# A change to a kernel

A Trainium2 kernel in raw Bass. Each change is traced through the code before it is run; then its result is given, and at the end why.

## The inputs

From the reference program:

~~~python
D_MODEL = 1024
BATCH = 1
SEQ = 256
DEPTH = 1
PLE_DIM = 256
HEAD_DIM = 64
A_Q_HEADS = 8
A_KV_HEADS = 2
A_GROUP = A_Q_HEADS // A_KV_HEADS
A_WINDOW = 128
B_HEADS = 8
B_PATTERNS = ((128, 1), (512, 4), (2048, 16))
N_HEADS_TOTAL = A_Q_HEADS + B_HEADS
A_Q = A_Q_HEADS * HEAD_DIM
A_KV = A_KV_HEADS * HEAD_DIM
B_W = B_HEADS * HEAD_DIM
D_IN = A_Q + 2 * A_KV + 3 * B_W
D_MIX = A_Q + B_W
D_FF = 2816
NUM_BUCKETS = 32
MAX_DISTANCE = 2048
BLOCK = 128
EPS = 1e-6
NEG_INF = -1e30
DEPTH_2 = 2
CTX_LEN = 256
GRID_W = 64
N_HEADS = 8
N_KV_HEADS = 2
KV_GROUP = N_HEADS // N_KV_HEADS
HEAD_DIM_2 = 128
ATTN_WIDTH = N_HEADS * HEAD_DIM_2
KV_WIDTH = N_KV_HEADS * HEAD_DIM_2
ROPE_AXIS_DIM = HEAD_DIM_2 // 2
ROPE_THETA = 10000.0
Q_BLOCK = 128
HYENA_WIDTH = D_MODEL // 2
HYENA_PROJ = 3 * HYENA_WIDTH
SHORT_CONV = 3
FILTER_EMB = 33
FILTER_BANDS = (FILTER_EMB - 1) // 2
FILTER_HIDDEN = 64
FILTER_OUT_GAIN = 0.05
DECAY_TARGET = 1e-2
FAST_DECAY_PCT = 0.3
SLOW_DECAY_PCT = 1.5
def setup_inputs(seed=0):
    out = dict(first_inputs(seed))
    for name, value in second_inputs(seed + 1).items():
        if name != "x":
            out[name + "_2"] = value
    return out
def setup_inputs(seed=0):
    import zlib
    import numpy as np
    out = dict(_drawn_inputs(seed))
    spreads = {}
    factors = {'sinks': 8.0,
     'ffn2_post_g': 3.675,
     'ple_pre_g': 4.846,
     'ctx_2': 3.844,
     'b_mod_2': 4.042,
     'q_norm_2': 8.0,
     'k_norm_2': 8.0,
     'conv_b_2': 8.0,
     'filt_freq_2': 3.848}
    for name, (base, spread) in spreads.items():
        noise = np.random.default_rng([zlib.crc32(name.encode()), seed]).standard_normal(out[name].shape)
        drawn = base * np.exp(spread * noise) if base else spread * noise
        out[name] = jnp.asarray(drawn.astype(out[name].dtype))
    for name, factor in factors.items():
        out[name] = (out[name] * factor).astype(out[name].dtype)
    return out
~~~

## The kernel

This version passes the check below. Parts that the changes do not touch are left out, as marked.

~~~python
from contextlib import ExitStack
import numpy as np
import concourse.bass as bass
from concourse import mybir
F32 = mybir.dt.float32
F32R = mybir.dt.float32r
ALU = mybir.AluOpType
ACT = mybir.ActivationFunctionType
AX = mybir.AxisListType
P = 128
D = 1024
KT = D // P
TX = 256
TB = 2 * TX
# ... lines 15 to 99 left out
FIRST_GAIN = "ffn1_pre_g"
def par_loads(g):
    return sum(at[0] == g for n, at in PAR_AT.items() if n != FIRST_GAIN) * (2 if g == 3 else 1)
# ... lines 103 to 190 left out
def two_blocks_kernel(nc, d):
    with ExitStack() as ctx:
        sems = {}
        def S(name):
            if name not in sems:
                sems[name] = ctx.enter_context(nc.semaphore(name))
            return sems[name]
# ... lines 198 to 204 left out
        X = at("X", [P, KT, TB], 0)
# ... lines 206 to 209 left out
        AHI1, ALO1 = AHL1[:, 0, 0:KT, :], AHL1[:, 1, 0:KT, :]
# ... lines 211 to 289 left out
        GM = sm("GM", [P, 2, 2, 8, 2])
# ... lines 291 to 297 left out
        PS = ctx.enter_context(nc.psum_tensor("PS", [P, 8, 512], F32))
        bias_rows = nc.dram_tensor("bias_rows", (16, 384), F32).ap()
        spectrum_rows = nc.dram_tensor("spectrum_rows", (P, 8, TX), F32).ap()
        def par(name, first=0, n=1):
            g, row, rows = PAR_AT[name]
            return PAR[:, g, row + first:row + first + n]
# ... lines 304 to 402 left out
        def _(sp):
# ... lines 404 to 444 left out
            def gate_up(stage, w, layer=None):
                view = w.rearrange("(k p) (t n) -> p k t n", p=P, t=2)
                def body(i, j, c):
                    load(i, c, view[:, :, :, bass.ds(lin(i, 3 * P, j * P), P)],
                         lambda r: r.rearrange("p (k t n) -> p k t n", k=KT, t=2), lambda ap, t: ap[:, :, t, :])
                    if layer == 0 and i is None and j == 2:
                        for name in PAR_AT:
                            if PAR_AT[name][0] == 0 and name != FIRST_GAIN:
# ... lines 453 to 548 left out
        def _(pool):
# ... lines 550 to 573 left out
            def tap_weights(layer):
                pool.wait_ge(S(("filter", "late")[layer]), FILTER_LOADS)
                for r, op in enumerate((ALU.add, ALU.subtract)):
                    pool.tensor_tensor(FWS[layer][:, r, :], FW4[layer][:, 0:HW], FW4[layer][:, HW:2 * HW], op).then_inc(S("f_w"), 1)
            def x_update(u, ks=range(KT)):
                for k in ks:
                    pool.wait_ge(S("xt"), KT * u + k + 1)
                    pool.tensor_tensor(X[:, k, 0:TX], X[:, k, 0:TX], TU[:, k, :], ALU.add).then_inc(S("xu"), 1)
            def ctx_over_rms(inst):
                pool.wait_ge(S("n_rtc"), inst + 1)
                for k in range(KT):
                    pool.tensor_tensor(SQ2[:, k, TX:TB], X[:, k, TX:TB], RT[:, TX:TB], ALU.mult).then_inc(S("xrc"), 1)
# ... lines 586 to 600 left out
            for layer in range(2):
# ... lines 602 to 604 left out
                for g in range(GROUPS[layer]):
                    front = HY[:, 8:12, TX * g:TX * g + P]
                    back = HY[:, 8:12, TX * g + P:TX * g + TX][:, :, ::-1]
                    for r, op in enumerate((ALU.add, ALU.subtract)):
# ... lines 609 to 626 left out
        def _(act):
# ... lines 628 to 643 left out
            def context_squares():
                act.wait_ge(S("c_ev"), 4)
                act.wait_ge(S("a_pv"), 4)
                for k in (0, 4):
                    act.activation(CSQ[:, k:k + 4, :], X[:, k:k + 4, TX:TB], ACT.Square).then_inc(S("xmc"), 4)
            def context_std():
                act.wait_ge(S("n_bcc"), 1)
                act.activation(CROOT, PS[:, 4, 0:64], ACT.Sqrt, scale=1.0 / D, bias=EPSC[:, 0:1]).then_inc(S("n_rtc"), 1)
            def context_his(ks):
                for k in ks:
                    act.wait_ge(S("xrc"), k + 1)
                    act.activation(AHI2[:, k, 1, :], CX[:, k, :], ACT.Identity, bias=MOD[:, 0, k, 1:2]).then_inc(S("ctx_hi"), 1)
# ... lines 656 to 676 left out
                        context_his(range(4 * (j - 7), 4 * (j - 7) + 4))
                    if inst == 1 and j in (4, 6, 8):
                        filter_sine(0, j // 2 - 2)
                steps(act, stage, body, tail=2)
            def norm_std(n_norm, t):
                act.wait_ge(S("n_ss"), n_norm + 1)
                if n_norm in ROW_BANK:
                    act.activation(grouped(n_norm, t), PS[:, STAT_BANK[n_norm], 0:32 * t], ACT.Sqrt, scale=1.0 / D, bias=EPSC[:, 0:1])\
                       .then_inc(S("n_std"), 1)
                else:
                    act.activation(RT[:, 0:P * t], stat_row(n_norm, t), ACT.Sqrt, scale=1.0 / D, bias=EPSC[:, 0:1])\
                       .then_inc(S("n_std"), 1)
            def root_table():
                act.wait_ge(S("const"), 5)
                act.activation(UNUSED[:, :], EPSC[:, 0:1], ACT.Sqrt)
            def context_row(n_norm):
                act.wait_ge(S("n_bcc"), CTX_DONE[n_norm] + 1)
                act.activation(RT[:, TX:TB], PS[:, CTX_BANK[n_norm], 0:TX], ACT.Copy).then_inc(S("n_rtc"), 1)
            def squares(src, dst, ready, ks=range(KT)):
                for k in ks:
                    ready(k)
                    act.activation(dst(k), src(k), ACT.Square).then_inc(S("n_sq"), 1)
            def gained(name, ready):
                for k in range(KT):
                    ready(k)
                    act.activation(AHI1[:, k, :], X[:, k, 0:TX], ACT.Identity, scale=par(name, k)).then_inc(S("act_hi"), 1)
                for k in range(0, KT, 4):
                    act.activation(SQ1[:, k:k + 4, :], X[:, k:k + 4, 0:TX], ACT.Square).then_inc(S("n_sq"), 4)
            def silus1(stage, inst, pre):
                def low_part(i, j, c):
                    act.wait_ge(S("pe_done"), lin(i, 3, c + 1))
                    if inst or j >= RING:
                        act.wait_ge(S("h"), lin(i, 3, FT * inst + j - RING + 1))
                    act.activation(GU[:, j % RING, :, :], ringw(j)[:, :, TX:TB], ACT.Copy).then_inc(S("gu_lo"), 1)
                def body(i, j, c):
                    if i is None and j == FT - 1:
                        first_hidden(inst, HB1, SHI1, TX)
                    if i is None and j == 0:
                        split_w(i, c + AHEAD)
                    if i is not None or j != 1:
                        low_part(i, j, c)
                        if i is not None or j < FT - 1:
                            split_w(i, c + AHEAD + 1)
                    if i is None and j == 0:
                        low_part(i, 1, c + 1)
                        split_w(i, c + AHEAD + 2)
                        norm_std(pre, 2)
                    act.wait_ge(S("gu"), lin(i, 3, FT * inst + j + 1))
                    act.activation(GU[:, j % RING, 0, :], GU[:, j % RING, 0, :], ACT.Silu).then_inc(S("sil"), 1)
                    if inst == 0 and i is None and j == 2:
                        act.wait_ge(S("par_ev"), 3)
                        act.wait_ge(S("const"), 2)
                        for v, name in enumerate(("c_2", "c_ctx_2")):
                            act.activation(SC[:, 4:].rearrange("p (k n) -> p k n", n=32)[:, :, v], par(name, 0, 8), ACT.Silu)\
                               .then_inc(S("sc"), 1)
                    if inst == 0 and i is None and j == 3:
                        act.wait_ge(S("p_ev"), 1)
                        act.activation(PHI[:, :, :], P32[:, :, :], ACT.Copy).then_inc(S("p_hi"), 1)
                steps(act, stage, body, tail=1, least=6)
            act.dma_start(IDENT[:, :], d["ident"]).then_inc(S("in_x"), 16)
            act.dma_start(GS[0:KT, 0, :], d[FIRST_GAIN].rearrange("a n -> (a n)").rearrange("(r n) -> r n", n=P)).then_inc(S("in_x"), 16)
            def x_out(b):
                act.wait_ge(S("tr_x"), b + 1)
                if b:
                    act.wait_ge(S("x_ev"), b)
# ... lines 742 to 765 stand in the diff
                f = f"ffn{inst + 1}"
                silus1(f + "_gu", inst, pre)
                down(f + "_dn", inst, HB1, SHI1, TX)
                for ks in (range(6), range(6, KT)):
                    if ks[0]:
                        root_table()
                    squares(lambda k: acc(k, TX), lambda k: SQ1[:, k, :], lambda k: acc_ready(act, f + "_dn", inst, k, TX), ks)
                norm_std(post, 2)
                if inst == 1:
                    break
                gained("attn_pre_g", lambda k: act.wait_ge(S("xu"), k + 1))
                def project(i, j, c):
                    if j == 0:
                        split_w(i, c + AHEAD)
                    if j < 8:
                        split_w(i, c + AHEAD + 1)
                    if j == 0:
                        norm_std(2, 2)
                steps(act, "b1_in", project)
                def keys_out(g):
                    act.wait_ge(S("a_tr"), g + 1)
                    if g >= 2:
                        act.wait_ge(S("a_pv"), g - 1)
                    act.activation(PT1[g % 2][:, :, :].rearrange("p h n -> p (h n)"), PS[:, 3:6, :].rearrange("p a n -> p (a n)"), ACT.Copy)\
                       .then_inc(S("a_pt"), 1)
                def mixed_hi(g):
                    act.wait_ge(S("a_pv"), g + 1)
                    act.activation(AHI1[:, 2 * g:2 * g + 2, :], PS[:, MIX_BANK[g], :].rearrange("p (t n) -> p t n", t=2), ACT.Copy)\
                       .then_inc(S("act_hi"), 2)
                def values_out():
                    for b in range(3):
                        act.wait_ge(S("vt_tr"), b + 1)
                        n = 4 if b < 2 else 2
                        act.activation(VT1[:, 4 * b:4 * b + n, :], PS[:, 3 + b, 0:n * P].rearrange("p (a n) -> p a n", n=P), ACT.Copy)\
                           .then_inc(S("vt_ev"), 1)
                for g in range(4):
                    s = g % 3
                    act.wait_ge(S("a_nm"), g + 1)
                    for b in range(8):
                        src = SB1[g][:, b, :] if b < 4 else SB0[g][:, b - 4, :]
                        act.activation(src, src, ACT.Exp, bias=NM1[:, s, b:b + 1], accum_out=SMX1[:, s, b:b + 1])\
                           .then_inc(S("a_ex"), 1)
                    if g < 2:
                        act.wait_ge(S("a_se0"), g + 1)
                        act.activation(SE[:, g, :], SE[:, g, :], ACT.Exp).then_inc(S("a_sink"), 1)
                    if g == 0:
                        values_out()
                mixed_hi(0)
                keys_out(2)
                mixed_hi(1)
                keys_out(3)
                mixed_hi(2)
                mixed_hi(3)
                act.wait_ge(S("mod_used"), GU_MODS + 17)
                root_table()
                for part in range(2):
                    for j in (range(3), range(3, 4))[part]:
                        split_w(None, FIRST["b1_out"] + j + AHEAD)
# ... lines 824 to 863 left out
            def modulated(n_norm, inst, which, shift, t, ready, squared=0):
                n = P * t
                squares(lambda k: X[:, k, 0:n], lambda k: SQ2[:, k, 0:n], ready, range(squared, KT))
                norm_std(n_norm, t)
                for k in range(KT):
                    act.wait_ge(S("xm"), KT * inst + k + 1)
                    act.activation(AHI2[:, k, 0, :], SQ2[:, k, 0:TX], ACT.Identity, bias=mod_tile(shift, k, 0))\
                       .then_inc(S("act_hi"), 1)
# ... lines 872 to 875 left out
            def ctx_modulated(inst, which, shift, ks=range(KT)):
                for k in ks:
                    act.wait_ge(S("xrc"), KT * inst + k + 1)
                    act.activation(SQ2[:, k, TX:TB], SQ2[:, k, TX:TB], ACT.Identity,
                                   scale=GM[:, layer, which, k, 1:2], bias=mod_tile(shift, k, 1)).then_inc(S("xmc"), 1)
# ... lines 881 to 886 left out
            for layer in range(2):
# ... lines 888 to 894 left out
                def query_pair(pair):
# ... lines 896 to 901 left out
                    act.activation(q2, q2, ACT.Identity, scale=par("q_norm_2", layer)).then_inc(S("h_gain"), 1)
                def hyena_tiles(q, m0):
                    if layer == 0 and m0 < HT:
                        act.wait_ge(S("y_tr"), 2)
                    for t in range(2):
                        m = m0 + t
                        act.activation(HY[:, m, 0:nt], win_out(layer, q)[:, t, :], ACT.Identity,
                                       scale=par("conv_w_2", 36 * layer + 12 + m), bias=par("conv_b_2", 12 * layer + m))\
# ... lines 910 to 916 left out
                def key_roots():
                    act.wait_ge(S("h_ss"), 6 * layer + 1)
                    act.activation(key_root(layer), PS[:, 7, 0:TX], ACT.Sqrt, scale=1.0 / DH2, bias=EPSC[:, 0:1])\
# ... lines 920 to 950 left out
                def exps(u):
# ... lines 952 to 954 left out
                    for t in range(2):
# ... lines 956 to 958 left out
                        act.activation(PB[:, s, t, 0:n], src, ACT.Exp, scale=RC[:, col:col + 1],
# ... lines 960 to 1063 left out
                def out_squares(ks):
                    squares(lambda k: X[:, k, 0:nt], lambda k: SQ2[:, k, 0:nt], updated, ks)
                def gained_hi(k):
                    updated(k)
                    act.activation(A2HI[:, k, 0:TX], X[:, k, 0:TX], ACT.Identity, scale=GM[:, 1, 1, k, 0:1]).then_inc(S("act_hi"), 1)
                out_squares(range(4))
                if layer == 1:
                    act.activation(A2HI[:, :, TX:WIDE], MOD[:, 1, 24:32, 0:1].broadcast_to([P, KT, 2]), ACT.Copy).then_inc(S("act_hi"), 1)
# ... lines 1072 to 1074 left out
                if layer == 1:
# ... lines 1076 to 1083 left out
                    for k in range(KT):
                        act.wait_ge(S("xm"), KT * 3 + k + 1)
                        act.activation(AHI2[:, k, 0, :], SQ2[:, k, 0:TX], ACT.Identity, bias=mod_tile(24, k, 0)).then_inc(S("act_hi"), 1)
# ... lines 1087 to 1120 left out
            squares(lambda k: X[:, k, 0:TX], lambda k: SQ1[:, k, :], lambda k: act.wait_ge(S("xd"), 2 * KT + k + 1))
            act.wait_ge(S("n_ss"), 13)
            act.activation(STD[:, 0:2], PS[:, 6, 0:2], ACT.Sqrt, scale=1.0 / D, bias=EPSC[:, 0:1]).then_inc(S("n_std"), 1)
            act.wait_ge(S("n_rt"), 13)
            act.wait_ge(S("out_tr"), 2)
            for a in range(2):
                act.activation(OUTS[:, 1, 512 * a:512 * a + 512], PS[:, OUT_BANK[1][a], :], ACT.Identity, scale=STD[:, 3:4])\
                   .then_inc(S("out_ev1"), 1)
        @block.vector
        def _(dve):
            def split_w(i, c):
# ... lines 1132 to 1134 left out
                dve.tensor_tensor(WLO[:, c % RING, :], RAW[:, c % RING, :], WHI[:, c % RING, :].bitcast(F32), ALU.subtract)\
                   .then_inc(S("lo_done"), 1)
            def split_h(i, inst, j, hb, shi, slo, n):
                dve.wait_ge(S("hs_hi"), lin(i, 3, FT // 2 * inst + j + 1))
                dve.tensor_tensor(slo[:, j % RING, :, 0:n], hb[:, bass.ds(lin(i, 6, 2 * j), 2), 0:n],
                                  shi[:, j % RING, :, 0:n].bitcast(F32), ALU.subtract).then_inc(S("hs_lo"), 1)
# ... lines 1141 to 1155 left out
            def context_scaled(ks):
                dve.wait_ge(S("n_bcc"), 2)
                for k in ks:
                    dve.scalar_tensor_tensor(out=CX[:, k, :], in0=X[:, k, TX:TB], scalar=GM[:, 0, 0, k, 1:2],
                                             in1=PS[:, 5, 0:TX], op0=ALU.mult, op1=ALU.mult).then_inc(S("xrc"), 1)
            def context_los(ks):
                for k in ks:
                    dve.wait_ge(S("ctx_hi"), k + 1)
                    dve.scalar_tensor_tensor(out=ALO2[:, k, 1, :], in0=CX[:, k, :], scalar=MOD[:, 0, k, 1:2],
                                             in1=AHI2[:, k, 1, :].bitcast(F32), op0=ALU.add, op1=ALU.subtract)                       .then_inc(S("ctx_lo"), 1)
# ... lines 1166 to 1188 left out
            def gain_columns(layer, w):
                first, name = ((8, "norm_mix_2"), (32, "norm_ffn_2"))[w]
                dve.scalar_tensor_tensor(out=GM[:, layer, w, :, :], in0=MOD[:, layer, first:first + 8, :], scalar=1.0,
                                         in1=over_tokens(par(name, 8 * layer, 8), 2), op0=ALU.add, op1=ALU.mult)
# ... lines 1193 to 1231 left out
                    if inst == 1 and j in (3, 5, 7):
                        network(0, j // 2 - 1)
                    if inst == 1 and j >= 9:
                        decay(0, j - 9)
                    if inst == 1 and i is None and j == 2:
                        mod_columns()
                    if inst == 1 and j == 4:
                        dve.wait_ge(S("mod_ev"), MAIN // 4)
                        gain_columns(0, 0)
                        gain_columns(0, 1)
                        dve.wait_ge(S("n_rtc"), 1)
                        dve.reciprocal(CROOT, CROOT).then_inc(S("n_rt2"), 1)
                    if inst == 1 and j in (6, 7):
                        context_scaled(range(4 * (j - 6), 4 * (j - 6) + 4))
                    if inst == 1 and j in (8, 9):
                        context_los(range(4 * (j - 8), 4 * (j - 8) + 4))
                steps(dve, stage, body, tail=2)
            def norm_row(n_norm, t, between=None):
                dve.wait_ge(S("n_std"), n_norm + 1)
                if n_norm in ROW_BANK:
                    dve.reciprocal(grouped_half(n_norm, 0), grouped_half(n_norm, 0)).then_inc(S("n_rt"), 1)
                    if t == 4:
                        dve.reciprocal(grouped_half(n_norm, 1), grouped_half(n_norm, 1)).then_inc(S("n_rt2"), 1)
                    if between:
                        between()
                    dve.wait_ge(S("n_bc"), ROWS_DONE[n_norm])
                    if n_norm in COPIED:
                        dve.tensor_copy(RT[:, 0:TX], PS[:, ROW_BANK[n_norm], 0:TX]).then_inc(S("n_copy"), 1)
                        dve.wait_ge(S("n_copy"), COPIED.index(n_norm) + 1)
                    return
                dve.reciprocal(RT[:, 0:P * t], RT[:, 0:P * t]).then_inc(S("n_rt"), 1)
                dve.wait_ge(S("n_rt"), n_norm + 1)
            def gained_lo(inst, name, ks=range(KT)):
                for k in ks:
                    dve.wait_ge(S("act_hi"), KT * inst + k + 1)
                    dve.scalar_tensor_tensor(out=ALO1[:, k, :], in0=X[:, k, 0:TX], scalar=par(name, k),
                                             in1=AHI1[:, k, :].bitcast(F32), op0=ALU.mult, op1=ALU.subtract)\
                       .then_inc(S("act_lo"), 1)
            def branch(src, gain, n_norm, inst=None, name=None):
                for k in range(KT):
                    dve.scalar_tensor_tensor(out=TU[:, k, :], in0=src(k), scalar=gain(k), in1=rms_row(n_norm),
                                             op0=ALU.mult, op1=ALU.mult).then_inc(S("xt"), 1)
                    if name and k >= 3:
                        gained_lo(inst, name, [k - 3])
                if name:
                    gained_lo(inst, name, range(KT - 3, KT))
            dve.memset(GS[:, 3, :], 0.0).then_inc(S("const"), 1)
            dve.memset(SC[:, :], 0.0).then_inc(S("const"), 1)
            dve.memset(ONES[:, :], 1.0).then_inc(S("const"), 1)
            dve.memset(EPSC[:, 0:1], EPS).then_inc(S("const"), 1)
            dve.memset(EPSC[:, 1:2], EPS * DH2).then_inc(S("const"), 1)
            def x_out(b):
                dve.wait_ge(S("tr_x"), b + 1)
                dve.wait_ge(S("x_ev"), b)
                dve.tensor_copy(X[:, 2 * b:2 * b + 2, 0:TX], PS[:, b, :].rearrange("p (t n) -> p t n", t=2)).then_inc(S("x_ev"), 1)
            def split_half(c, part):
                dve.wait_ge(S("hi_done"), 2 * c + part + 1)
                a = CH // 2 * part
                dve.tensor_tensor(WLO[:, c, a:a + CH // 2], RAW[:, c, a:a + CH // 2], WHI[:, c, a:a + CH // 2].bitcast(F32), ALU.subtract)\
# ... lines 1291 to 1305 stand in the diff
                for n, g in enumerate((0, 2, 1, 3)):
                    first = KT if g == 0 else 0
                    dve.tensor_copy(PAR[:, g, first:PAR_USED[g]], PS[:, 7, n * P + first:n * P + PAR_USED[g]]).then_inc(S("par_ev"), 1)
            def embedding_rows():
                dve.wait_ge(S("tr_par"), 3)
                dve.tensor_copy(P32[:, :, :], PS[:, 6, :].rearrange("p (t n) -> p t n", t=2)).then_inc(S("p_ev"), 1)
                dve.wait_ge(S("in_bias"), 64)
                dve.wait_ge(S("tr_par"), 4)
                dve.scalar_tensor_tensor(out=EXT[:, :], in0=PS[0:16, 7, 0:384], scalar=DH1 ** 0.5, in1=MASK[:, :], op0=ALU.mult, op1=ALU.add)\
                   .then_inc(S("ext_ev"), 1)
                dve.wait_ge(S("p_hi"), 1)
                dve.tensor_tensor(PLO[:, :, :], P32[:, :, :], PHI[:, :, :].bitcast(F32), ALU.subtract).then_inc(S("p_lo"), 1)
                dve.wait_ge(S("par_ev"), 5)
                dve.tensor_scalar(HG[:, 0, :], par("ffn1_post_g", 0, 8), 0.5, None, ALU.mult).then_inc(S("hg"), 1)
                dve.tensor_scalar(HG[:, 1, :], par("ffn2_post_g", 0, 8), 0.5, None, ALU.mult).then_inc(S("hg"), 1)
                dve.wait_ge(S("in_bias"), 64)
                dve.tensor_scalar(SINK[:, 1, :], SINK[:, 0, :], -1.0, None, ALU.mult).then_inc(S("hg"), 1)
                dve.memset(SEL[:, 0:7], 0.0)
                dve.memset(SEL[:, 7:8], 1.0)
                dve.memset(SEL[:, 8:39], 0.0)
            def context(part):
                for b in range(2 * part, 2 * part + 2):
                    dve.wait_ge(S("tr_c"), b + 1)
                    dve.tensor_copy(X[:, 2 * b:2 * b + 2, TX:TB], PS[:, 6 + b % 2, :].rearrange("p (t n) -> p t n", t=2))\
                       .then_inc(S("c_ev"), 1)
            for inst, (pre, post) in enumerate(((0, 1), (4, 5))):
                f = f"ffn{inst + 1}"
                def both_parts(i, j):
                    dve.wait_ge(S("gu_lo"), lin(i, 3, FT * inst + j + 1))
                    dve.tensor_tensor(GU[:, j % RING, :, :], ringw(j)[:, :, 0:TX], GU[:, j % RING, :, :], ALU.add).then_inc(S("gu_sum"), 1)
                def hidden1(i, j, c):
                    if i is None and j == FT - 1:
                        first_hidden(inst, HB1, SHI1, SLO1, TX)
                    if i is None and j == 0:
                        split_w(i, c + AHEAD)
                    if i is not None or j != 1:
                        both_parts(i, j)
                    if i is None and j == 0:
                        split_w(i, c + AHEAD + 1)
                        both_parts(i, 1)
                        split_w(i, c + AHEAD + 2)
                        norm_row(pre, 2)
                        if inst == 0:
                            later_parameters()
                    dve.wait_ge(S("gu_sum"), lin(i, 3, FT * inst + j + 1))
                    dve.tensor_tensor(GU[:, j % RING, :, :], GU[:, j % RING, :, :], over_tiles(RT[:, 0:TX], 2), ALU.mult)\
                       .then_inc(S("gu"), 1)
                    if i is not None or 1 < j < FT - 1:
                        split_w(i, c + AHEAD + 1)
                    dve.wait_ge(S("sil"), lin(i, 3, FT * inst + j + 1))
                    dve.tensor_tensor(HB1[:, bass.ds(lin(i, 3, j), 1), :], GU[:, j % RING, 0:1, :], GU[:, j % RING, 1:2, :],
                                      ALU.mult).then_inc(S("h"), 1)
                    if inst == 0 and i is None and 3 <= j < 8:
                        if j == 3:
                            embedding_rows()
                        elif j in (5, 7):
                            context(j // 2 - 2)
                steps(dve, f + "_gu", hidden1, tail=1, least=9)
                down(f + "_dn", inst, HB1, SHI1, SLO1, TX)
# ... lines 1365 to 1397 left out
                def score_maxima(g):
# ... lines 1399 to 1409 left out
                    dve.tensor_tensor(SE[:, s, :].rearrange("p (t h) -> p t h", t=2), NM1[:, s, :].rearrange("p (t h) -> p t h", t=2),
                                      sinks, ALU.subtract).then_inc(S("a_se0"), 1)
# ... lines 1412 to 1424 left out
                def mixed_lo(g):
                    dve.wait_ge(S("act_hi"), 2 * KT + 2 * g + 2)
                    dve.tensor_tensor(ALO1[:, 2 * g:2 * g + 2, :], PS[:, MIX_BANK[g], :].rearrange("p (t n) -> p t n", t=2),
                                      AHI1[:, 2 * g:2 * g + 2, :].bitcast(F32), ALU.subtract).then_inc(S("act_lo"), 2)
# ... lines 1429 to 1448 left out
                for j in range(4):
# ... lines 1450 to 1452 left out
                    dve.tensor_tensor(FB[:, 2 * j:2 * j + 2, :], ring1(j), over_tokens(par("b_out", 2 * j, 2), TX), ALU.add)\
# ... lines 1454 to 1456 left out
                branch(lambda k: FB[:, k, :], lambda k: par("attn_post_g", k), 3, 3, "ffn2_pre_g")
            c = FIRST["ple_gate"] + 1
            dve.wait_ge(S("hi_done"), split_parts(c))
            for a in (0, CH // 2):
                dve.tensor_tensor(WLO[:, c % RING, a:a + CH // 2], RAW[:, c % RING, a:a + CH // 2],
                                  WHI[:, c % RING, a:a + CH // 2].bitcast(F32), ALU.subtract).then_inc(S("lo_done"), 1)
# ... lines 1463 to 1484 left out
            for k in range(KT):
                dve.scalar_tensor_tensor(out=TU[:, k, :], in0=FB[:, k, :], scalar=par("ple_post_g", k), in1=rms_row(7),
                                         op0=ALU.mult, op1=ALU.mult).then_inc(S("xt"), 1)
                if k in X_SHARED:
                    dve.wait_ge(S("xt"), 3 * KT + k + 1)
                    dve.tensor_tensor(X[:, k, 0:TX], X[:, k, 0:TX], TU[:, k, :], ALU.add).then_inc(S("xv"), 1)
            split_w(None, FIRST["ple_gate"] + 3 + AHEAD)
            def modulated(n_norm, inst, a_inst, which, shift, t, extra=0, between=None):
                halves = t // 2
                norm_row(n_norm, t, between)
                def low(k):
                    dve.wait_ge(S("act_hi"), KT * a_inst + extra + k + 1)
                    dve.scalar_tensor_tensor(out=ALO2[:, k, 0, :], in0=SQ2[:, k, 0:TX], scalar=MOD[:, layer, shift + k, 0:1],
                                             in1=AHI2[:, k, 0, :].bitcast(F32), op0=ALU.add, op1=ALU.subtract)\
                       .then_inc(S("act_lo"), 1)
                for k in range(KT):
                    dve.scalar_tensor_tensor(out=SQ2[:, k, 0:TX], in0=X[:, k, 0:TX], scalar=GM[:, layer, which, k, 0:1],
# ... lines 1502 to 1508 left out
            def ctx_low(inst, ks=range(KT)):
                for k in ks:
                    dve.wait_ge(S("ctx_hi"), KT * inst + k + 1)
                    dve.tensor_tensor(ALO2[:, k, 1, :], SQ2[:, k, TX:TB], AHI2[:, k, 1, :].bitcast(F32), ALU.subtract)\
                       .then_inc(S("ctx_lo"), 1)
            for layer in range(2):
# ... lines 1515 to 1519 left out
                def keys():
                    dve.wait_ge(S("h_krow"), layer + 1)
                    for kv in range(2):
                        dve.scalar_tensor_tensor(out=QKV[:, 8 + kv, :], in0=QKV[:, 8 + kv, :], scalar=par("k_norm_2", layer),
# ... lines 1524 to 1543 left out
                def tapped(q, m0):
                    n = HY_TURN[layer][q]
                    dve.wait_ge(S("hy_mid"), 12 * layer + 2 * n + 2)
                    for t in range(2):
# ... lines 1548 to 1550 left out
                        dve.scalar_tensor_tensor(out=y3[:, :, 1:TX], in0=u3[:, :, 0:TX - 1], scalar=par("conv_w_2", 36 * layer + m),
                                                 in1=y3[:, :, 1:TX], op0=ALU.mult, op1=ALU.add).then_inc(S("hy_taps"), 1)
                        dve.wait_ge(S("hy_taps"), turn + 1)
                        dve.scalar_tensor_tensor(out=y3[:, :, 0:TX - 1], in0=u3[:, :, 1:TX],
                                                 scalar=par("conv_w_2", 36 * layer + 24 + m), in1=y3[:, :, 0:TX - 1],
# ... lines 1556 to 1559 left out
                def spectra(y):
# ... lines 1561 to 1574 left out
                    dve.tensor_tensor(YS[:, h, 0:2, :], YT1[:, :, :], YT2[:, :, :], ALU.subtract).then_inc(S("y_mul"), 1)
# ... lines 1576 to 1580 left out
                def convolved(y):
# ... lines 1582 to 1587 left out
                    dve.tensor_tensor(out[:, :, P:TX][:, :, ::-1], even, ODD[:, :, :], ALU.subtract)\
# ... lines 1589 to 1591 left out
                def gated_lo():
                    for m in range(HT):
                        dve.wait_ge(S("hh_hi"), HT * layer + m + 1)
                        dve.tensor_tensor(HLO[:, m, 0:nt], HY[:, 8 + m, 0:nt], HHI[:, m, 0:nt].bitcast(F32), ALU.subtract)\
# ... lines 1596 to 1606 left out
                def keys_lo():
                    dve.wait_ge(S("qk_hi"), split_count(layer, -1))
                    dve.tensor_tensor(QKLO[:, 8:10, :], QKV[:, 8:10, :], KHI[:, :, :].bitcast(F32), ALU.subtract).then_inc(S("qk_lo"), 1)
                def queries_lo(b):
                    heads, tokens = query_block(b)
                    dve.wait_ge(S("qk_hi"), split_count(layer, b))
                    dve.tensor_tensor(QKLO[:, heads, tokens], QKV[:, heads, tokens], QHI[b % 4][:, :, :].bitcast(F32), ALU.subtract)\
                       .then_inc(S("qk_lo"), 1)
                def maxima(u):
# ... lines 1616 to 1619 left out
                    dve.tensor_reduce(NM[:, s, 2:4], src, AX.X, ALU.max, negate=True).then_inc(S("b_nm"), 1)
# ... lines 1621 to 1717 left out
                for k in range(KT):
                    dve.wait_ge(S("a2_hi"), KT * layer + k + 1)
                    dve.tensor_tensor(A2LO[:, k, 0:nt], QKV[:, k, 0:nt], A2HI[:, k, 0:nt].bitcast(F32), ALU.subtract)\
                       .then_inc(S("a2_lo"), 1)
                split_w(None, FIRST[f"oh{layer}"] + 1 + AHEAD)
                def merged_lo(ks):
                    for k in ks:
                        dve.wait_ge(S("mg_hi"), KT * layer + k + 1)
                        dve.tensor_tensor(ALO2[:, k, 0:nt // TX, :], in_halves(MG[:, k, 0:nt]), AHI2[:, k, 0:nt // TX, :].bitcast(F32), ALU.subtract)\
# ... lines 1727 to 1760 left out
                def gated_update(src, m, gate, sem):
                    for v in range(nt // TX):
                        g = slice(TX * v, TX * v + TX)
                        dve.scalar_tensor_tensor(out=X[:, m, g], in0=src[:, g], scalar=MOD[:, layer, gate + m, v:v + 1],
                                                 in1=X[:, m, g], op0=ALU.mult, op1=ALU.add).then_inc(S(sem), 1)
                def gained_low(ks):
                    if ks[0] == 0:
                        dve.wait_ge(S("act_hi"), 8 * KT + 1)
                        dve.tensor_tensor(A2LO[:, :, TX:WIDE], MOD[:, 1, 24:32, 0:1].broadcast_to([P, KT, 2]),
                                          A2HI[:, :, TX:WIDE].bitcast(F32), ALU.subtract).then_inc(S("act_lo"), 1)
                    for k in ks:
                        dve.wait_ge(S("act_hi"), 8 * KT + 1 + k + 1)
                        dve.scalar_tensor_tensor(out=A2LO[:, k, 0:TX], in0=X[:, k, 0:TX], scalar=GM[:, 1, 1, k, 0:1],
                                                 in1=A2HI[:, k, 0:TX].bitcast(F32), op0=ALU.mult, op1=ALU.subtract)\
                           .then_inc(S("act_lo"), 1)
# ... lines 1776 to 1831 left out
                for m in range(KT):
                    acc_ready(dve, f"dn{layer}", inst, m, nt)
                    gated_update(acc(m, nt), m, 40, "xd")
                    if layer == 1 and m % 2:
                        for k in (m - 1, m):
                            dve.wait_ge(S("xd"), 2 * KT + k + 1)
                            dve.tensor_scalar(YF[:, k, :], X[:, k, 0:TX], par("norm_final_2", k), None, ALU.mult).then_inc(S("yf"), 1)
# ... lines 1839 to 1848 left out
        def _(pe):
# ... lines 1850 to 2090 left out
            def norm_rows(n_norm):
                for v in range(n_stat(n_norm) // 2):
                    if v == 0:
                        pe.wait_ge(S("n_rt"), n_norm + 1)
                    else:
                        pe.wait_ge(S("n_rt2"), CTX_DONE[n_norm])
                    bank = CTX_BANK[n_norm] if v else ROW_BANK[n_norm]
                    for g in range(4):
                        last = pe.matmul(PS[:, bank, 64 * g:64 * g + 64], IDENT[:, 32 * g:32 * g + 1].broadcast_to([P, P]),
                                         grouped_half(n_norm, v), start=True, stop=True)
                    last.then_inc(S("n_bcc" if v else "n_bc"), 1)
            def norm_sum_added(count, n_norm):
                pe.wait_ge(S("n_pre"), 3 * count + 3)
                pe.matmul(stat_row(n_norm, 2), ONES[:, :], SQ1[:, 0, :], start=True, stop=True).then_inc(S("n_ss"), 1)
            def wait_k(sem, before):
                return lambda k: pe.wait_ge(S(sem), before + k + 1)
            pe.wait_ge(S("in_x"), 48)
            pe.transpose(PS[:, 4, 0:KT], GS[0:KT, 0, :], IDENT[0:KT, 0:KT]).then_inc(S("tr_par"), 1)
            for b in range(4):
                if b == 2:
                    pe.wait_ge(S("in_x_end"), 16)
                for k in (2 * b, 2 * b + 1):
                    for t in range(2):
                        last = pe.transpose(PS[:, b, k % 2 * TX + t * P:k % 2 * TX + t * P + P], XS[:, t, k * P:k * P + P], IDENT[:, :])
                last.then_inc(S("tr_x"), 1)
            pe.wait_ge(S("const"), 5)
            spare(7, 3)
            def later_parameters():
                for n, g in enumerate((0, 2, 1, 3)):
                    rows = PAR_USED[g]
                    pe.wait_ge(S(f"in_par{g}"), 16 * par_loads(g))
                    last = pe.transpose(PS[:, 7, n * P:n * P + rows], GS[0:rows, g, :], IDENT[0:rows, 0:rows])
                last.then_inc(S("tr_par"), 1)
            def embedding_rows():
                pe.wait_ge(S("in_rows"), 32)
                pe.wait_ge(S("n_std"), 1)
                for k in range(2):
                    for t in range(2):
                        last = pe.transpose(PS[:, 6, k * TX + t * P:k * TX + t * P + P], PST[:, t, k * P:k * P + P], IDENT[:, :])
                last.then_inc(S("tr_par"), 1)
                pe.wait_ge(S("in_bias"), 64)
                pe.wait_ge(S("par_ev"), 5)
                pe.matmul(PS[0:16, 7, 0:384], REL[:, :], ONEHOT[:, :], start=True, stop=True).then_inc(S("tr_par"), 1)
            def context(part):
                if part == 0:
                    pe.wait_ge(S("p_ev"), 1)
                    pe.wait_ge(S("ext_ev"), 1)
                else:
                    pe.wait_ge(S("c_ev"), 2)
                for b in range(2 * part, 2 * part + 2):
                    for k in (2 * b, 2 * b + 1):
                        for t in range(2):
                            last = pe.transpose(PS[:, 6 + b % 2, k % 2 * TX + t * P:k % 2 * TX + t * P + P], CS[:, t, k * P:k * P + P],
                                                IDENT[:, :])
                    last.then_inc(S("tr_c"), 1)
            for inst, (pre, post) in enumerate(((0, 1), (4, 5))):
                f = f"ffn{inst + 1}"
                def gate_up(i, j, c):
# ... lines 2149 to 2155 stand in the diff
                             behind=BEHIND if inst == 1 and first else (), begun=len(BEHIND) if inst == 1 and i is None and j == 1 else 0)
                    if j == 2 and i is None:
                        norm_sum_added(2 * inst, pre)
                    if inst == 0 and 2 <= j < 8:
                        if j == 2:
                            later_parameters()
                        elif j == 3:
                            embedding_rows()
                        elif j in (5, 7):
                            context(j // 2 - 2)
                    if inst == 0 and 9 <= j < GU_MODS + 9:
                        if j == 9:
                            pe.wait_ge(S("sc"), 2)
                            pe.wait_ge(S("c_ev"), 4)
                        modulation(j - 9)
                for j in range(FT):
                    gate_up(None, j, FIRST[f + "_gu"] + j)
                pe.wait_ge(S("gu_sum"), FT * (inst + 1) - 1)
                down(f + "_dn", inst, SHI1, SLO1, TX, post, SQ1)
                if inst == 0:
                    modulation(FILLED)
                norm_sums(post, 2, SQ1, range(6, KT))
                if inst == 1:
                    break
                modulation(FILLED + 1)
                norm_rows(1)
                modulation(FILLED + 2, FILLED + 3)
                def project(i, j, c):
                    if j >= 6:
                        pe.wait_ge(S("zt"), 2 * (j - 6) + 1)
                    out = ringz(j)
                    by_columns(i, c, [out[:, 0, :], out[:, 1, :]], AHI1, ALO1, TX,
                               ready=wait_k("act_lo", KT) if i is None and j == 0 else None, next_out=ringz(1)[:, 0, :],
                               behind=BEHIND if j == 0 else (), begun=len(BEHIND) if j == 1 else 0)
                    if j == 2:
                        norm_sum_added(1, 2)
                steps(pe, "b1_in", project)
                modulation(*range(FILLED + 4, FILLED + 6))
                def scores(g):
                    bank = SCORE_BANK[g]
                    if g >= 2:
                        pe.wait_ge(S("a_sb"), 8 * (g if g == 3 else 1))
                    elif g == 0:
                        pe.wait_ge(S("zt"), 18)
                    for hl, first_queries in ((1, True), (0, False), (3, True), (1, False), (2, False), (3, False), (0, True), (2, True)):
                        h = 4 * g + hl
                        p0 = 64 * (h % 2)
                        if (hl, first_queries) == (0, True):
                            pe.wait_ge(S("a_s"), 2 * g + 1)
                        if h < 8:
                            q = Z[p0:p0 + 64, h // 2, :]
                            k = Z[p0:p0 + 64, 4, :] if h // 4 == h % 2 else KS[p0:p0 + 64, :]
                        else:
                            q, k = Z[p0:p0 + 64, 6 + (h - 8) // 2, :], Z[p0:p0 + 64, 10 + (h - 8) // 2, :]
                        if first_queries:
                            last = pe.matmul(PS[:, bank + 2, hl * P:hl * P + P], q[:, 0:P], k[:, 0:P], start=True, stop=True)
                        else:
                            last = pe.matmul(PS[:, bank + hl % 2, hl // 2 * TX:hl // 2 * TX + TX], q[:, P:TX], k[:, :],
                                             start=True, stop=True)
# ... lines 2215 to 2229 left out
                def mixed(g):
# ... lines 2231 to 2234 left out
                    elif g >= 2:
                        pe.wait_ge(S("act_lo"), 2 * KT + 2 * g - 2)
# ... lines 2237 to 2271 left out
                for j in range(4):
# ... lines 2273 to 2275 left out
                    by_columns(None, FIRST["b1_out"] + j, [out[:, 0, :], out[:, 1, :]], AHI1, ALO1, TX,
                               ready=wait_k("act_lo", 2 * KT) if j == 0 else None,
# ... lines 2278 to 2324 left out
            for j in range(4):
# ... lines 2326 to 2332 left out
                by_columns(None, FIRST["ple_gate"] + j, [out[:, 0, :], out[:, 1, :]], AHI1, ALO1, TX,
                           ready=wait_k("act_lo", 4 * KT) if j == 0 else second_half if j == 1 else None, between=norms)
# ... lines 2335 to 2340 left out
            for layer in range(2):
# ... lines 2342 to 2495 left out
                for q, (kind, m0) in enumerate(WIN[layer]):
# ... lines 2497 to 2508 left out
                    if q == 0 and layer == 0:
                        by_columns(None, c, [o[:, 0:TX] for o in outs], AHI2, ALO2, TX, ready=wait_k("act_lo", 5 * KT),
                                   next_out=win_out(layer, 1)[:, 0, :], behind=BEHIND_WIN, begin=False)
                    elif q == 0:
                        by_columns(None, c, outs, AHI2, ALO2, n, ready=wait_k("act_lo", KT * (5 + 2 * layer)),
# ... lines 2514 to 2602 left out
                def gained_ready(k):
# ... lines 2604 to 2607 left out
                    pe.wait_ge(S("act_lo"), 8 * KT + 1 + k + 1)
                def gate_up2(i, j, c):
# ... lines 2610 to 2616 left out
                    if layer == 1:
                        if j >= RING:
                            pe.wait_ge(S("gu_sum"), lin(i, 3, 2 * FT + j - RING + 1))
                        by_pairs(i, c, ringw(j), AHL2[:, :, 0, :, :], ready=wait_k("act_lo", NORMED_AT) if i is None and j == UNNORMED else None)
# ... lines 2621 to 2625 left out
                    if i is None and j == 0 and layer == 0:
                        by_halves(c, outs, AHI2, ALO2, ("act_lo", 6 * KT), ("ctx_lo", KT))
                    else:
                        by_columns(i, c, outs, AHI2, ALO2, nt,
                                   ready=wait_k("act_lo", KT * (6 + 2 * layer)) if i is None and j == 0 else None)
# ... lines 2631 to 2662 left out
~~~

## The check

Each version is built for the chip and then run in the instruction-level simulator with its race detector on. The run must end, and the outputs must be finite and agree with the reference within bounds. A version can fail by a data race, a semaphore race, a deadlock, NaN or inf, wrong values, a read of memory that it has not written, or a refusal by the build. The simulator fills memory that was never written with NaN and refuses most reads of bytes that still belong to an earlier tile.

## Change 1, to the kernel above

~~~diff
--- before.py
+++ after.py
@@ -742,24 +742,25 @@
                 act.activation(X[:, 2 * b:2 * b + 2, 0:TX], PS[:, b, :].rearrange("p (t n) -> p t n", t=2), ACT.Copy)\
                    .then_inc(S("x_ev"), 1)
             def first_gained(b):
-                act.wait_ge(S("x_ev"), b + 1)
-                for k in (2 * b, 2 * b + 1):
-                    act.activation(AHI1[:, k, :], X[:, k, 0:TX], ACT.Identity, scale=par(FIRST_GAIN, k)).then_inc(S("act_hi"), 1)
+                act.wait_ge(S("tr_x"), b + 1)
+                for t in range(2):
+                    act.activation(AHI1[:, 2 * b + t, :], PS[:, b, t * TX:t * TX + TX], ACT.Identity, scale=par(FIRST_GAIN, 2 * b + t))\
+                       .then_inc(S("act_hi"), 1)
             def split_half(c, part):
                 act.wait_ge(S((f"raw{c}", f"raw_end{c}")[part]), 32)
                 a = CH // 2 * part
                 act.activation(WHI[:, c, a:a + CH // 2], RAW[:, c, a:a + CH // 2], ACT.Copy).then_inc(S("hi_done"), 1)
-            x_out(0)
             act.wait_ge(S("par_ev"), 1)
-            first_gained(0)
-            first_gained(1)
-            x_out(2)
+            for b in range(3):
+                first_gained(b)
             split_half(0, 0)
-            first_gained(2)
             first_gained(3)
             split_half(0, 1)
+            x_out(0)
             split_half(1, 0)
+            x_out(2)
             split_half(1, 1)
+            act.wait_ge(S("x_ev"), 4)
             for k in range(0, KT, 4):
                 act.activation(SQ1[:, k:k + 4, :], X[:, k:k + 4, 0:TX], ACT.Square).then_inc(S("n_sq"), 4)
             for inst, (pre, post) in enumerate(((0, 1), (4, 5))):
@@ -1291,15 +1292,22 @@
                    .then_inc(S("lo_done"), 1)
             dve.wait_ge(S("tr_par"), 1)
             dve.tensor_copy(PAR[:, 0, 0:KT], PS[:, 4, 0:KT]).then_inc(S("par_ev"), 1)
+            def first_low(b):
+                for t in range(2):
+                    k = 2 * b + t
+                    dve.wait_ge(S("act_hi"), k + 1)
+                    dve.scalar_tensor_tensor(out=ALO1[:, k, :], in0=PS[:, b, t * TX:t * TX + TX], scalar=par(FIRST_GAIN, k),
+                                             in1=AHI1[:, k, :].bitcast(F32), op0=ALU.mult, op1=ALU.subtract)\
+                       .then_inc(S("act_lo"), 1)
+            dve.wait_ge(S("par_ev"), 1)
+            for b in range(3):
+                first_low(b)
+            split_half(0, 0)
+            first_low(3)
+            split_half(0, 1)
             x_out(1)
-            dve.wait_ge(S("par_ev"), 1)
-            gained_lo(0, FIRST_GAIN, range(4))
+            split_half(1, 0)
             x_out(3)
-            split_half(0, 0)
-            dve.wait_ge(S("x_ev"), 4)
-            gained_lo(0, FIRST_GAIN, range(4, KT))
-            split_half(0, 1)
-            split_half(1, 0)
             split_half(1, 1)
             def later_parameters():
                 dve.wait_ge(S("tr_par"), 2)
@@ -2149,7 +2157,8 @@
                     first = i is None and j == 0
                     if first and inst == 0:
                         pe.wait_ge(S("par_ev"), 1)
-                        pe.wait_ge(S("x_ev"), 4)
+                    if i is None and inst == 0 and j in (1, 2):
+                        pe.wait_ge(S("x_ev"), 2 * j)
                     if j >= RING:
                         pe.wait_ge(S("gu_sum"), lin(i, 3, FT * inst + j - RING + 1))
                     by_pairs(i, c, ringw(j), AHL1, ready=wait_k("act_lo", 3 * KT * inst) if first else None, next_out=ringw(j + 1),
~~~

### Trace

1. Hunks in order.
 - ACT `first_gained(b)`: now waits `tr_x` b+1 and reads PSUM `PS[:, b, ...]` for t=0,1 into `AHI1[:, 2b+t]`, with `act_hi` +1 each. It read `X` after `x_ev` before.
 - ACT prologue: gains for banks 0, 1, 2, `split_half(0,0)`, gain 3, `split_half(0,1)`, `x_out(0)`, `split_half(1,0)`, `x_out(2)`, `split_half(1,1)`, then a new `x_ev` 4 wait before the squares.
 - DVE: new `first_low(b)` reads `PS[:, b, ...]` and `AHI1`, writes `ALO1`, `act_lo` +1. `x_out(1)` and `x_out(3)` move later.
 - PE: `x_ev` 4 at j=0 is replaced by `x_ev` 2 at j=1 and 4 at j=2, for inst 0.

2. Can the new order deadlock? ACT passes `par_ev` 1 (DVE's first copy) and needs `tr_x` 1..4, which PE gives after its loads. DVE's `first_low` needs `act_hi` 1..8, and all eight come before `x_out(0)` on ACT. DVE `split_half(0,0)` and `(0,1)` need `hi_done` 1 and 2, both issued by ACT before `x_out(0)`. DVE `x_out(1)` waits `x_ev` 1, from ACT `x_out(0)`, which waits only `tr_x` 1. ACT `x_out(2)` waits `x_ev` 2. DVE `split_half(1,0)` needs `hi_done` 3, issued by ACT before `x_out(2)`; `x_out(3)` waits `x_ev` 3. ACT's wait for 4 then follows. The chain has no cycle.

3. Is `x_ev` still a sound counter? Its increments alternate ACT, DVE, ACT, DVE, each waiting for the previous count (`if b: act.wait_ge(S("x_ev"), b)` and `dve.wait_ge(S("x_ev"), b)`). Value 2 can only mean banks 0 and 1 copied. `act_hi` has ACT alone here and `act_lo` DVE alone, so no semaphore race appears.

4. Are `X` reads still guarded? The squares read all eight k-tiles, half of them written by DVE; the added `act.wait_ge(S("x_ev"), 4)` closes that. `AHI1` and `ALO1` no longer read `X`.

5. Could PE overwrite banks 0 to 3 before `x_out` reads them? At j=0 it waits `par_ev` 1, which guards bank 4. The waits `2 * j` at j=1 and j=2 fit ring slots of banks 0,1 and then 2,3. The definition of `ringw` is left out. `next_out=ringw(j + 1)` at j=0 could touch ring slot 1 early, but `behind` is `()` for inst 0 and `begun` is 0 at j=1; the body of `by_pairs` is left out. Nothing printed shows an early write.
 The new direct reads are covered as well: `ready` at j=0 uses `act_lo`, and for the last tile, k=7, it demands 8, after every `first_low`, itself after every `first_gained`.

6. Values and operands. `FIRST_GAIN` tiles are `PAR` group 0 rows 0..7, guarded by `par_ev` 1 on both engines. The transposed tile k=2b+t sits at `k % 2 * TX` = t*256 of bank b, matching the slice. The copied `X` was fp32 from the same bytes, so the product and residual are unchanged. `scalar_tensor_tensor` has one PSUM tensor input and one SBUF tensor input, which stays within the single-PSUM-input limit. Partitions all start at 0.

7. Do two engines now use one PSUM bank at once? First trip, b=0: ACT runs t=0 on `PS[:, 0, 0:256]` and raises `act_hi` to 1. Without waiting, it issues t=1 on `PS[:, 0, 256:512]`. DVE's first instruction waits only `dve.wait_ge(S("act_hi"), k + 1)` = 1, then reads `PS[:, 0, 0:256]`. One fp32 bank is 512 columns, so both reads are in bank 0 and all four quadrants. ACT's t=1 does not wait for `act_lo`, and DVE's t=0 does not wait for `act_hi` 2. No line orders the pair.

8. Does the missing order matter when both only read? The bytes differ and nothing is written, so an address-only comparison would accept it. The Trainium skill's PSUM page says otherwise: two different engines on one bank and quadrant collide even for a ScalarE read with a VectorE read on disjoint columns, and the readers mostly get wrong data. It also says hardware does not arbitrate, so nothing delays one read for the other.

9. The same pair recurs at b=1, 2 and 3: DVE k=2b is released by `act_hi` 2b+1 while ACT is on k=2b+1 of the same bank. For b=3, k=6 is released at 7 while ACT reads k=7. DVE may lag behind, but no wait forces it to.

10. Other pairs: ACT `x_out(0)` reads bank 0 after its own gains with no `act_lo` wait, so `first_low(0)` on DVE is unordered against it also. DVE `x_out(1)` follows `x_ev` 1, hence ACT's bank 1 gains; that one is ordered. ACT `x_out(2)` follows `x_ev` 2, hence `first_low(2)` on the DVE FIFO. DVE `x_out(3)` follows all ACT reads of bank 3 through `x_ev` 3.

11. Before the diff, the ACT and DVE bank reads here were `x_out` only, one engine per bank. Elsewhere, `mixed_hi` reads its whole bank in one instruction and `mixed_lo` waits for both counts, `2 * KT + 2 * g + 2`. PE `scores` likewise holds `(0, True)`, whose operands start at another partition half, behind an `a_s` wait before it writes bank+2. These printed places keep bank users apart; the new pair does not.

12. Weighing: deadlock, semaphore counts, stale `X`, values and operand rules close on printed lines. The ring reuse leans on left-out definitions without a visible fault. What remains is the ACT t=1 read against the DVE t=0 read of one bank, unordered in each of four trips and likely to overlap in time. The forecast is a PSUM bank conflict, reported as a race; the doubt is whether the detector counts two reads.

Verdict before the run: it fails with a data race (chance of passing: 42 in 100).

### Result

The version failed with a data race.

~~~text
PsumBankConflict: PSUM bank conflict (core 0): DVE READ(PS) and the earlier Activation READ(PS) both use PSUM bank 0, partitions 0-31, and nothing orders them: the earlier instruction is Activation instruction #4 and engine DVE is only synchronized with Activation instructions through #3.
Prior Instruction I-1341 : ACT Activation out=[dt.float32r@AHL1_53_set+256:[[8192, 128], [1, 256]]] in=[dt.float32@PS_set+256:[[4096, 128], [1, 256]], 0, dt.float32@PAR_174_set+1:[[512, 128], [1, 1]], 0] func=ActivationFunctionType.Identity  update:S[act_hi]++1
Current Instruction I-3265 : DVE TensorScalarPtr wait:S[act_hi]>=1 out=[dt.float32r@AHL1_53_set+4096:[[8192, 128], [1, 256]]] in=[dt.float32@PS_set:[[4096, 128], [1, 256]], dt.float32@PAR_174_set:[[512, 128], [1, 1]], dt.float32@AHL1_53_set:[[8192, 128], [1, 256]]] op0=AluOpType.mult reverse0=False op1=AluOpType.subtract reverse1=False apply_transpose=False is_tensor_scalar_addr=False is_scalar_tensor_tensor=True is_tensor_tensor_scan=False negate_second_output=False  update:S[act_lo]++1
~~~

## Trying a fix

Steps 7 and 9 found it: ACT's #4 is the t=1 gain at PS+256, and DVE's wait for act_hi>=1 covers only through #3. Step 10's x_out(0) has the same gap: it needs act_lo 2, while first_low(b) needs act_hi 2b+2.

~~~diff
--- before.py
+++ after.py
@@ -738,4 +738,5 @@
             def x_out(b):
                 act.wait_ge(S("tr_x"), b + 1)
+                act.wait_ge(S("act_lo"), 2 * b + 2)
                 if b:
                     act.wait_ge(S("x_ev"), b)
@@ -1296,5 +1297,5 @@
                 for t in range(2):
                     k = 2 * b + t
-                    dve.wait_ge(S("act_hi"), k + 1)
+                    dve.wait_ge(S("act_hi"), 2 * b + 2)
                     dve.scalar_tensor_tensor(out=ALO1[:, k, :], in0=PS[:, b, t * TX:t * TX + TX], scalar=par(FIRST_GAIN, k),
                                              in1=AHI1[:, k, :].bitcast(F32), op0=ALU.mult, op1=ALU.subtract)\
~~~

Each bank now passes from both ACT gains to both DVE residuals and only then to its copy. All eight gains precede ACT's first copy, and first_low(0) needs only two of them, so neither new wait closes a cycle. The counts 2b+2 match one increment per tile. The remaining doubt is the PE change: ringw and by_pairs are left out, and an early write through next_out at j=0 could meet a bank not yet copied. Chance of passing: 80 in 100.

The patched version passed the check.

The pass confirms that the added waits close the reported read pair. It does not show which wait closes what, and the patched version was not run on a chip. The patch cures the fault with real order and keeps the change. It gives up the overlap of DVE's first residual with ACT's second gain in a bank. For `x_out(2)` the new `act_lo` wait is redundant, since `x_ev` 2 already follows `first_low(2)`.

## Why change 1 failed

Two engines may not use one PSUM bank and quadrant at the same time, reads against reads and disjoint columns included. A chip would be exposed too: the Trainium skill's PSUM page measures ScalarE-read with VectorE-read as a collision that mostly returns wrong data. Before the change, the gains and residuals read `X` in SBUF, and in this prologue one `x_out` copy on one engine was the only reader of each of banks 0 to 3.

The trace in hindsight. The forecast was right. Step 7 decided it, and step 12's doubt, whether the detector counts two reads, is settled by the message. Step 10's pair, `x_out(0)` against `first_low(0)`, was unordered by the code, though the failing run did not report it; the patched version orders it with `act_lo` 2. Step 11 is false in "were `x_out` only": DVE also read bank 4 with `PS[:, 4, 0:KT]`. Step 12 is false in "What remains is the ACT t=1 read against the DVE t=0 read": step 10's pair also remained. Step 5's ring slots of "banks 0,1 and then 2,3" rested on the left-out `ringw`; the pass of the patched version, which keeps PE's `x_ev` waits, supports it in the simulator.

To carry over. When a change makes two of TensorE, ScalarE and VectorE use one PSUM bank and quadrant, check that a wait orders every access of one against every access of the other there, whichever comes first, disjoint columns and reads against reads included.
